# A change to a kernel

A Trainium2 kernel in raw Bass for eight cores. Each change is traced through the code before it is run; then its result is given, and at the end why.

## The inputs

From the reference program:

~~~python
D_MODEL = 2048
BATCH = 4
SEQ = 2048
DEPTH = 2
POOL_WIDTH = D_MODEL // 2
POOL_GROUPS = 4
POOL_GROUP_DIM = POOL_WIDTH // POOL_GROUPS
POOL_WINDOWS = (2, 4, 8, 16)
RWKV_WIDTH = D_MODEL // 2
RWKV_HEAD_DIM = 64
RWKV_HEADS = RWKV_WIDTH // RWKV_HEAD_DIM
DECAY_LORA = 64
AAA_LORA = 64
MV_LORA = 32
RMS_EPS = 1e-6
LNX_EPS = 64e-5
N_SHIFT_COLS = 4 * RWKV_WIDTH + DECAY_LORA + AAA_LORA
N_IN = 2 * POOL_WIDTH + N_SHIFT_COLS + 2 * D_MODEL
def setup_inputs(seed: int = 0) -> dict:
    key = jax.random.key(seed)
    ks = jax.random.split(key, 32)
    f32 = jnp.float32
    nrm = lambda k, shape, s: jax.random.normal(k, shape, f32) * s
    L, Lm = DEPTH, DEPTH - 1
    H, N = RWKV_HEADS, RWKV_HEAD_DIM
    return {
        "x": nrm(ks[0], (BATCH, SEQ, D_MODEL), 1.0),
        "c": nrm(ks[1], (BATCH, D_MODEL), 1.0),
        "w_ada": nrm(ks[2], (L, D_MODEL, 3 * D_MODEL), D_MODEL ** -0.5),
        "b_ada": nrm(ks[3], (L, 3 * D_MODEL), 0.02),
        "g_pre": 1.0 + nrm(ks[4], (L, D_MODEL), 0.05),
        "w_in": nrm(ks[5], (L, D_MODEL, N_IN), D_MODEL ** -0.5),
        "w_pool": nrm(ks[6], (L, POOL_GROUPS, POOL_GROUP_DIM, POOL_GROUP_DIM), POOL_GROUP_DIM ** -0.5),
        "pool_scale": jax.random.uniform(ks[7], (L, POOL_WIDTH), f32, 0.5, 1.5),
        "mu_shift": jax.random.uniform(ks[8], (L, N_SHIFT_COLS), f32, 0.0, 1.0),
        "w_decay_up": nrm(ks[9], (L, DECAY_LORA, RWKV_WIDTH), DECAY_LORA ** -0.5),
        "w0": jax.random.uniform(ks[10], (L, RWKV_WIDTH), f32, -3.0, 1.0),
        "w_aaa_up": nrm(ks[11], (L, AAA_LORA, RWKV_WIDTH), AAA_LORA ** -0.5),
        "a0": nrm(ks[12], (L, RWKV_WIDTH), 0.5),
        "w_mv_down": nrm(ks[13], (Lm, D_MODEL, MV_LORA), D_MODEL ** -0.5),
        "mu_mv": jax.random.uniform(ks[14], (Lm, MV_LORA), f32, 0.0, 1.0),
        "w_mv_up": nrm(ks[15], (Lm, MV_LORA, RWKV_WIDTH), MV_LORA ** -0.5),
        "mv0": nrm(ks[16], (Lm, RWKV_WIDTH), 0.5),
        "k_k": 0.85 + nrm(ks[17], (L, RWKV_WIDTH), 0.05),
        "k_a": 1.0 + nrm(ks[18], (L, RWKV_WIDTH), 0.05),
        "r_k": nrm(ks[19], (L, H, N), 0.1),
        "lnx_g": 1.0 + nrm(ks[20], (L, RWKV_WIDTH), 0.05),
        "lnx_b": nrm(ks[21], (L, RWKV_WIDTH), 0.02),
        "w_br_a": nrm(ks[22], (L, POOL_WIDTH, D_MODEL), POOL_WIDTH ** -0.5),
        "w_br_b": nrm(ks[23], (L, RWKV_WIDTH, D_MODEL), RWKV_WIDTH ** -0.5),
        "w_out": nrm(ks[24], (L, D_MODEL, D_MODEL), D_MODEL ** -0.5),
        "g_post": 1.0 + nrm(ks[25], (L, D_MODEL), 0.05),
    }
~~~

## The kernel

This version passes the check below. Parts that the changes do not touch are left out, as marked.

~~~python
import numpy as np
import concourse.bass as bass
import concourse.mybir as mybir
from concourse.bass_utils import run_bass_kernel_spmd
F32 = mybir.dt.float32
BF16 = mybir.dt.bfloat16
I32 = mybir.dt.int32
AF = mybir.ActivationFunctionType
ALU = mybir.AluOpType
AX = mybir.AxisListType
D = 2048
NT = 2048
# ... lines 13 to 17 left out
LNX_EPS = 64e-5
W = 512
NPR = 8
NSI = 4 * NPR
U0, ZA0, R0, K0, V0, Z0, LO0, GA0 = 0, 1024, 2048, 3072, 4096, 5120, 6144, 6272
CG_PRE, CPSC, CMU, CMU_LO, CMU_MV = 0, 16, 24, 56, 57
CW0, CA0, CMV0, CKK, CKA, CRK, CLG, CLB = 58, 66, 74, 82, 90, 98, 106, 114
# ... lines 25 to 27 left out
DHW, DHA, DHMV, DKA2, DOKA, DHKK, DNKK, DHPS = 34, 42, 50, 58, 66, 74, 82, 90
# ... lines 29 to 31 left out
HSZ = 32768
NPT = 20
# ... lines 34 to 46 left out
    def up(self, name, *label, by=1):
        n = self.total.get(name, 0) + by
        self.total[name] = n
        assert (name,) + label not in self.now, (name, label)
        self.now[(name,) + label] = n
        return self.handle(name), by
    def dma(self, name, *label):
        return self.up(name, *label, by=16)
    def at(self, name, *label):
        if self.counts is None:
            return self.handle(name), 1
        return self.handle(name), self.counts[(name,) + label]
    def so_far(self, name):
        return self.handle(name), self.total[name]
class Ring:
# ... lines 62 to 73 left out
    def ap(self, *label):
        return self.aps[self.where[label] % len(self.aps)]
    def free(self, *label):
        return self.sig.handle("%s%d" % (self.name, self.where[label] % len(self.aps))), 1
# ... lines 78 to 80 left out
class Eng:
# ... lines 82 to 85 left out
    def wait_ge(self, sem, val):
        if val <= 0 or self.had.get(sem.name, 0) >= val:
            return
        self.had[sem.name] = val
        if self.held is not None:
            self.e.wait_ge(*self.held)
            self.held = None
        if ATTACH:
            self.held = (sem, val)
        else:
            self.e.wait_ge(sem, val)
# ... lines 97 to 105 left out
    def mm(self, out, lhsT, rhs, start=True, stop=True):
        return self._on(self.e.matmul(out, lhsT, rhs, start=start, stop=stop))
    def tr(self, out, in_, ident):
        return self._on(self.e.transpose(out, in_, ident))
    def act(self, out, in_, func, bias=None, scale=1.0, accum=None):
        kw = {}
        if bias is not None:
            kw["bias"] = bias
        if accum is not None:
            kw["accum_out"] = accum
        return self._on(self.e.activation(out=out, in_=in_, func=func, scale=scale, **kw))
    def copy(self, out, in_, scale=1.0):
        return self.act(out, in_, AF.Copy, scale=scale)
    def tt(self, out, a, b, op):
        return self._on(self.e.tensor_tensor(out=out, in0=a, in1=b, op=op))
    def ts1(self, out, a, s, op):
        return self._on(self.e.tensor_single_scalar(out=out, in_=a, scalar=s, op=op))
    def ts2(self, out, a, s1, s2, op0, op1):
        return self._on(self.e.tensor_scalar(out=out, in0=a, scalar1=s1, scalar2=s2, op0=op0, op1=op1))
    def stt(self, out, a, s, b, op0, op1):
        return self._on(self.e.scalar_tensor_tensor(out=out, in0=a, scalar=s, in1=b, op0=op0, op1=op1))
    def cp(self, out, in_):
        return self._on(self.e.tensor_copy(out=out, in_=in_))
# ... lines 129 to 167 left out
def is_full(l, tb):
    return l == 0 or tb >= 2
# ... lines 170 to 172 left out
def pseq(l, si, ni):
    p, tb = divmod(si, 4)
    return 4 * si + ni if l == 0 else 12 * p + (0, 2, 4, 8)[tb] + ni
# ... lines 176 to 194 left out
        for tb in (range(4) if l == 0 else (2, 3)):
# ... lines 196 to 202 left out
    p, tb = divmod(si, 4)
# ... lines 204 to 253 left out
def emit(nc, counts):
    S = Signals(nc, counts)
    up, dm, at = S.up, S.dma, S.at
# ... lines 257 to 287 left out
    ident = sb("ident", [128, 128], BF16)
# ... lines 289 to 293 left out
    bd1 = sb("bd1", [128, 128], BF16)
    bdm = sb("bdm", [128, 128], BF16)
    sel1 = sb("sel1", [128, 2], BF16)
    selm = sb("selm", [128, 2], BF16)
    selb = sb("selb", [128, 4, 128], BF16)
# ... lines 299 to 312 left out
    FA, FB = pF[:, 0:512], pF[:, 512:1024]
    FC = nc.alloc_psum_tensor("pFC", [128, 512], F32).ap()
    BU = nc.alloc_psum_tensor("pBU", [128, 512], F32).ap()
    BY = nc.alloc_psum_tensor("pBY", [128, 512], F32).ap()
    FCb = FC.bitcast(BF16)
    FCu = FC.rearrange("p (u x) -> p u x", x=64)
# ... lines 319 to 325 stand in the diff
    def un(h, c):
        return h * 4 + c // 2
    def halfs(c):
        return slice((c % 2) * 64, (c % 2) * 64 + 64)
    def hds(h):
        return slice(h * 64, h * 64 + 64)
    def v3(x):
        return x.rearrange("p (c t) -> p c t", t=64)
    def col(l, c):
        return cols[l][:, c:c + 1]
    def dc(l, c):
        return dcs[l][:, c:c + 1]
# ... lines 338 to 345 left out
    class Ph0:
        A.reset(0)
        hT = big[:, 0:HSZ].rearrange("p (a b) -> p a b", b=NT)
# ... lines 349 to 371 left out
        e.act(thc, cT, AF.Tanh, scale=0.5).then_inc(*up("act_setup", "thc"))
# ... lines 373 to 420 left out
    def newton_dve(e, ev, lab, v, ti, nb):
# ... lines 422 to 424 left out
        def own(step):
            e.wait_ge(*at(ev, "newton", step, *lab))
# ... lines 427 to 511 left out
        for tb in range(4):
            mod(e, 0, Ph0.hT, tb, "act")
    def gsc_dve(e, l):
        e.stt(gsc, modc[l][:, 16:32], 1.0, cols[l][:, CG_PRE:CG_PRE + 16], ALU.add, ALU.mult).then_inc(*up("dve_setup", "gsc", l))
    def ph0_dve(e):
# ... lines 517 to 522 left out
        e.tt(modc[0][:, 0:32], BU[:, 0:32], cols[0][:, CB_ADA:CB_ADA + 32], ALU.add).then_inc(*up("dve_setup", "modc0"))
        e.wait_ge(*at("dve_setup", "modc0"))
        gsc_dve(e, 0)
        e.wait_ge(*at("dve_setup", "gsc", 0))
        for tb in range(4):
            mod(e, 0, Ph0.hT, tb, "dve")
    class Main:
        def __init__(m, l, hT, off):
# ... lines 531 to 537 stand in the diff
            A.reset(off)
            T = A.take
            m.pw = [T([128, 16, 128], BF16) for _ in range(4)]
            m.pl0 = 0 if l == 0 else HF
            m.plb = [T([128, NT - m.pl0], BF16) for _ in range(2)]
# ... lines 543 to 558 left out
            m.z2 = [T([128, W], F32) for _ in range(m.nb)]
            m.wl = [T([128, 8], F32) for _ in range(4)]
            m.Wt = T([128, 8, 65], F32)
            m.ktt, m.vtk = ([T([128, 4, 128], BF16) for _ in range(2)] for _ in range(2))
            m.BR = [T([128, 8, 128], BF16).rearrange("p u (a t) -> p u a t", a=2) for _ in range(2)]
            m.AX, m.AP = (T([128, 8, 128], BF16).rearrange("p u (a t) -> p u a t", a=2) for _ in range(2))
            m.mRK = [T([128, 8, 64], BF16) for _ in range(2)]
            m.Mt = T([128, 8, 128], BF16)
# ... lines 567 to 573 stand in the diff
            m.f_y = T([128, W], F32)
            m.yb, m.bxB = (T([128, W], BF16) for _ in range(2))
            m.yo = [T([128, W], BF16) for _ in range(2)]
            m.vt = T([128, 3, 8], F32)
            m.n2 = T([128, 8], F32)
            m.hlE, m.hlB, m.hTE, m.hTB = (T([128, 128], BF16) for _ in range(4))
# ... lines 580 to 596 left out
    def tsl(tb):
        return slice(tb * W, (tb + 1) * W)
# ... lines 599 to 629 left out
        for tb in range(4):
# ... lines 631 to 654 left out
        for tb in range(4):
# ... lines 656 to 683 left out
        for tb in range(4):
# ... lines 685 to 701 left out
        kind, i, a, b, tb = g[:5]
# ... lines 703 to 733 left out
    def dense_pool(e, m, g):
        l = m.l
        kind, i, a, b, tb, _, last = g
# ... lines 737 to 745 left out
    def evict_act(e, m, g):
        l = m.l
        lab = kind, i, a, b, tb = g[:5]
        H = m.ring.ap(*lab)
# ... lines 750 to 781 left out
    def evict_dve(e, m, g):
        l = m.l
        lab = kind, i, a, b, tb = g[:5]
        H = m.ring.ap(*lab)
# ... lines 786 to 824 left out
        p, tb = divmod(k, 4)
# ... lines 826 to 838 left out
    def pool_dve(e, m, lab):
        l = m.l
        kind, i, a, b, tb = lab
# ... lines 842 to 844 left out
        cur, n, sh, lo = m.ub, 0, 1, 1
        e.wait_ge(*m.last_pool(lab))
        while sh < wwin:
            nb = bufs[n % 2]
# ... lines 849 to 866 left out
    def store_sp(e, m, g):
# ... lines 868 to 873 left out
        elif kind == "w":
# ... lines 875 to 877 left out
            e.dma(yabT[dt * 128:(dt + 1) * 128, tsl(tb)], m.st[n % 2]).then_inc(*dm("s_st%d" % (n % 2), l, n))
    def add_labels(m):
# ... lines 880 to 888 left out
        def last_zq(n):
            g = sts[n - 1]
            return m.ring.emptied(*g) if g[0] == "w" else (S.handle("dve_D"), 0)
        def last_ub(lab):
            n = [u[1:] for u in us].index(lab[1:])
            return at("dve_D", l, *us[n - 1]) if n else (S.handle("dve_D"), 0)
# ... lines 895 to 921 stand in the diff
        p, tb = divmod(k, 4)
        full = is_full(l, tb)
        ps_ = slice(p * 128, (p + 1) * 128)
        ar = m.ar[k % 2]
        def u(*s):
            return up("pe_E", l, *s, k)
        if j == 1:
# ... lines 929 to 966 stand in the diff
            e.wait_ge(*at("act_E", l, "vb", k))
            e.wait_ge(*at("dve_E", l, "kt", k))
            Hb = H.bitcast(BF16)
            for b in range(4):
                e.tr(Hb[:, b * 128:(b + 1) * 128], m.kt[:, b * 128:(b + 1) * 128], ident)
                i = e.tr(Hb[:, 512 + b * 128:512 + (b + 1) * 128], m.vb[:, b * 128:(b + 1) * 128], ident)
            i.then_inc(*u("T1"))
        elif j == 17:
            H, was = m.ring.take("T2", k)
            e.wait_ge(*was)
            e.wait_ge(*at("dve_E", l, "bt", k))
            Hb = H.bitcast(BF16)
# ... lines 979 to 982 left out
    def e_act(e, m, k, j):
        l = m.l
        p, tb = divmod(k, 4)
        full = is_full(l, tb)
        q = k % 2
        def u(*s):
            return up("act_E", l, *s, k)
        def y_done():
            if k >= 2:
                e.wait_ge(*at("pe_B", l, "S", 7, k - 2))
                if is_full(l, (k - 2) % 4):
                    e.wait_ge(*at("pe_B", l, "y", k - 2))
        if j == 0:
            e.wait_ge(*at("dve_P", l, pseq(l, k, 0)))
            if k >= 1:
                e.wait_ge(*at("pe_E", l, "ss", k - 1))
            e.act(m.bxE[0], m.f[0], AF.Square, scale=col(l, CKK + p)).then_inc(*u("kk2"))
        elif j == 1:
            e.wait_ge(*at("pe_E", l, "w", k))
            if k >= 1 and is_full(l, (k - 1) % 4):
# ... lines 1003 to 1014 stand in the diff
                e.wait_ge(*at("dve_L", l, "one"))
            e.act(m.Wt[:, :, 1:65], v3(m.S_), AF.Exp, scale=-C0).then_inc(*u("W"))
            if k >= 3:
                e.wait_ge(*at("dve_B", l, "G", 7, k - 3))
            e.act(m.wl[k % 4], v3(m.S_)[:, :, 63], AF.Exp, scale=-C0).then_inc(*u("wl"))
            e.wait_ge(*at("act_E", l, "wl", k))
# ... lines 1021 to 1027 stand in the diff
                e.wait_ge(*at("pe_E", l, "T1", k - 1))
            e.copy(m.vb, m.fv[k % 2]).then_inc(*u("vb"))
            if full:
                e.wait_ge(*at("dve_P", l, pseq(l, k, 3)))
                e.wait_ge(*at("dve_E", l, "S", k))
                e.act(m.sg, m.f[3], AF.Tanh, scale=0.5).then_inc(*u("tz"))
        elif j == 15:
            Hb = m.ring.ap("T1", k).bitcast(BF16)
            e.wait_ge(*at("pe_E", l, "T1", k))
            y_done()
            e.copy(m.ktt[q].rearrange("p b x -> p (b x)"), Hb[:, 0:512])
            e.copy(m.vtk[q].rearrange("p b x -> p (b x)"), Hb[:, 512:1024]).then_inc(*m.ring.free("T1", k))
        elif j == 17:
            Hb = m.ring.ap("T2", k).bitcast(BF16)
            e.wait_ge(*at("pe_E", l, "T2", k))
# ... lines 1043 to 1048 left out
    def e_dve(e, m, k, j):
        l = m.l
        p, tb = divmod(k, 4)
        full = is_full(l, tb)
        ar = m.ar[k % 2]
        at_, rt = v3(ar[:, 0, :]), v3(ar[:, 1, :])
        def u(*s):
            return up("dve_E", l, *s, k)
        def own(*s):
            e.wait_ge(*at("dve_E", l, *s, k))
        if j == 2:
            e.wait_ge(*at("act_E", l, "low", k))
            e.ts2(m.sg, m.sg, 0.5, 0.5, ALU.mult, ALU.add).then_inc(*u("sig"))
        elif j == 3:
            own("sig")
            if k >= 1:
                e.wait_ge(*at("dve_E", l, "bt", k - 1))
            e.scan(m.S_, smask, m.sg).then_inc(*u("S"))
        elif j == 4:
            e.wait_ge(*at("act_E", l, "loa", k))
            if k >= 1:
                e.wait_ge(*at("dve_E", l, "rk" if is_full(l, (k - 1) % 4) else "kt", k - 1))
# ... lines 1071 to 1093 stand in the diff
            if k >= 1:
                e.wait_ge(*at("pe_E", l, "tr", k - 1))
# ... lines 1096 to 1128 stand in the diff
                e.wait_ge(*at("pe_F", l, 1, k - 1))
# ... lines 1130 to 1148 stand in the diff
        ps_ = slice(p * 128, (p + 1) * 128)
        if j == 0 and l == 0:
            e.wait_ge(*at("dve_P", l, pseq(l, k, 1)))
            e.dma(vfT[ps_, tsl(tb)], m.fv[k % 2]).then_inc(*dm("s_vf%d" % (k % 2), k))
        elif j == 0 and l == 1:
            if k >= 1:
                e.wait_ge(*at("dve_E", l, "v", k - 1))
            e.dma(m.vfb, vfT[ps_, tsl(tb)]).then_inc(*dm("l_vf", k))
    def f_pe(e, m, k, n):
        l = m.l
        full = is_full(l, k % 4)
# ... lines 1160 to 1162 left out
        def u():
            return up("pe_F", l, n, k)
# ... lines 1165 to 1174 left out
        elif n == 1:
# ... lines 1176 to 1178 left out
            for (h, c) in u2:
                u_, hv = un(h, c), halfs(c)
                i = e.mm(FCu[hv, u_, :], m.NP[0][hv, u_, 0, :], idx64[hv, :])
            i.then_inc(*u())
        elif n <= 7:
# ... lines 1184 to 1194 left out
            if s < 5:
                for (h, c) in u2:
                    u_, hv = un(h, c), halfs(c)
                    e.mm(FCu[hv, u_, :], NPa[hv, u_, 0, :], M[hv, u_, :])
            for (h, c) in u2:
                u_, hv = un(h, c), halfs(c)
# ... lines 1201 to 1207 left out
            if s == 0:
                for (h, c) in u2:
                    u_, hv = un(h, c), halfs(c)
                    i = e.mm(Fu[hv, u_, 64:128], m.mAK[hv, u_, :], m.vtk[q][hv, c // 2, h * 64:(h + 1) * 64])
            i.then_inc(*u())
        elif n == 8:
            e.wait_ge(*at("dve_F", l, "mP", k))
            e.wait_ge(*m.ring.emptied("T2", k))
            for (h, c) in u2:
                u_, hv = un(h, c), halfs(c)
                i = e.mm(Fu[hv, u_, :], m.mP[hv, u_, :], m.AX[hv, u_, :, :])
            i.then_inc(*u())
        else:
            e.wait_ge(*at("act_F", l, "AP", k))
            for (h, c) in u2:
                u_, hv = un(h, c), halfs(c)
# ... lines 1224 to 1228 left out
        def u(*s):
            return up("act_F", l, *s, k)
# ... lines 1231 to 1253 left out
    def f_dve(e, m, k, n):
        l = m.l
        full = is_full(l, k % 4)
# ... lines 1257 to 1259 left out
        def u(*s):
            return up("dve_F", l, *s, k)
# ... lines 1262 to 1285 left out
        elif n == 7:
            e.wait_ge(*at("dve_F", l, "P", 4, k))
            if k >= 1:
                e.wait_ge(*at("pe_F", l, 8, k - 1))
            e.tt(m.mP, Fu[:, :, 64:128], m.NP[1][:, :, 1, :], ALU.add).then_inc(*u("mP"))
        elif n == 9 and full:
            e.wait_ge(*at("act_F", l, "Mt", k))
            e.wait_ge(*at("dve_E", l, "rt", k))
            if k >= 1 and is_full(l, (k - 1) % 4):
                e.wait_ge(*at("pe_B", l, "y", k - 1))
            e.tt(m.R2.rearrange("p (cc par) x -> p par cc x", par=2), Fm[:, :, :, 64:128],
                 m.ar[q][:, 1, :].rearrange("p (cc par x) -> p par cc x", par=2, x=64), ALU.add).then_inc(*u("R2"))
    def b_pe(e, m, k, j):
        l = m.l
        tb = k % 4
        full = is_full(l, tb)
        q = k % 2
        if j < 16 and j % 2 == 0:
# ... lines 1304 to 1316 stand in the diff
            for h in range(2):
# ... lines 1318 to 1328 stand in the diff
        full = is_full(l, tb)
        if j < 16 and j % 2 == 0:
            c = j // 2
# ... lines 1332 to 1357 stand in the diff
            for b in range(4):
                i = e.mm(H[:, b * 128:(b + 1) * 128], selb[:, b, :], m.hTB)
            i.then_inc(*up("pe_B", l, "bc", k))
    def b_act(e, m, k, j):
        l = m.l
        tb = k % 4
        full = is_full(l, tb)
        if j < 16 and j % 2 == 1:
            c = j // 2
            e.wait_ge(*at("dve_B", l, "G", c, k))
# ... lines 1368 to 1374 stand in the diff
            e.copy(m.yb, BY).then_inc(*up("act_B", l, "yb", k))
            if k >= 1 and is_full(l, (k - 1) % 4):
                e.wait_ge(*at("dve_B", l, "yo", k - 1))
            e.copy(m.f_y, BY).then_inc(*up("act_B", l, "fy", k))
        elif full and j == 16:
            e.wait_ge(*at("dve_B", l, "yc", k))
            if k >= 1 and is_full(l, (k - 1) % 4):
                e.wait_ge(*at("pe_B", l, "var", k - 1))
            e.act(m.bxB, m.f_y, AF.Square).then_inc(*up("act_B", l, "sq", k))
    def b_dve(e, m, k, j):
        l = m.l
        p, tb = divmod(k, 4)
        full = is_full(l, tb)
        def u(*s):
            return up("dve_B", l, *s, k)
        def own(*s):
            e.wait_ge(*at("dve_B", l, *s, k))
        if j < 16 and j % 2 == 0:
# ... lines 1393 to 1395 left out
            if c == 0 and tb == 0:
                if k >= 1:
                    e.wait_ge(*at("dve_B", l, "G", 7, k - 1))
                if k >= 1:
                    e.wait_ge(*at("act_B", l, "H", 6, k - 1))
                    e.wait_ge(*at("dve_B", l, "Hb", 6, k - 1))
                e.cp(m.G, BU[:, 0:64]).then_inc(*u("G", c))
            else:
                if c > 0:
                    wprev = wl[:, c - 1:c]
                    e.wait_ge(*at("act_B", l, "H", c - 1, k))
                else:
                    wprev = m.wcm if tb == 2 else m.wl[(k - 1) % 4][:, 7:8]
                    e.wait_ge(*at("act_B", l, "H", 7, k - 1))
                kb, cb = (k, c - 1) if c > 0 else (k - 1, 7)
                if hb_made(l, kb % 4, cb):
                    e.wait_ge(*at("dve_B", l, "Hb", cb, kb))
                e.stt(m.G, m.G, wprev, BU[:, 0:64], ALU.mult, ALU.add).then_inc(*u("G", c))
            if c == 6 and tb == 1:
# ... lines 1415 to 1427 stand in the diff
                e.wait_ge(*at("pe_B", l, "tr", k - 1))
# ... lines 1429 to 1443 stand in the diff
        def u(*s):
# ... lines 1445 to 1451 stand in the diff
            own("o2")
            y_ = k % 2
            if k >= 2 and is_full(l, (k - 2) % 4):
                e.wait_ge(*at("s_yo%d" % y_, l, k - 2))
            elif k >= 4 and l == 1:
                e.wait_ge(*at("s_yo%d" % y_, l, k - 4))
            e.stt(m.yo[y_], m.f_y, 0.5, m.z2[k % m.nb], ALU.mult, ALU.mult).then_inc(*u("yo"))
    def hb_made(l, tb, c):
        return is_full(l, tb) if c < 7 else tb < 3 and is_full(l, tb + 1)
    def b2_dve(e, m, k, j):
        l = m.l
        tb = k % 4
        if j < 16 and j % 2 == 1:
            c = j // 2
            if hb_made(l, tb, c):
# ... lines 1467 to 1475 stand in the diff
        y = m.vt[:, 1, :]
        l = m.l
        def d(step):
            return up("dve_B", l, ("newton", step), k)
        def own(step):
            e.wait_ge(*at("dve_B", l, ("newton", step), k))
        e.ts1(ti, v.bitcast(I32), 1, ALU.logical_shift_right).then_inc(*d("s"))
        own("s")
        e.ts2(ti, ti, -1.0, MAGIC, ALU.mult, ALU.add).then_inc(*d("y0"))
        own("y0")
        for i in range(3):
            e.tt(nb, v, y, ALU.mult).then_inc(*d(("a", i)))
            own(("a", i))
            e.stt(nb, nb, -0.5, y, ALU.mult, ALU.mult).then_inc(*d(("b", i)))
            own(("b", i))
            e.stt(y, nb, 1.5, y, ALU.add, ALU.mult).then_inc(*d(("c", i)))
            own(("c", i))
# ... lines 1493 to 1499 stand in the diff
        before = m.slots[k - 1][1][NPT] if j == 0 and k > 0 else []
        return before + m.slots[k][1][j]
    def main_pe(e, m):
        prelude_pe(e, m)
        for k in range(NSI + 2):
            for j in range(NPT):
                if k >= 2:
                    b_pe(e, m, k - 2, j)
                if 1 <= k <= NSI and j % 2 == 0:
                    f_pe(e, m, k - 1, j // 2)
                if k >= 2:
# ... lines 1511 to 1518 stand in the diff
            for j in range(NPT):
                if k >= 2:
                    b_act(e, m, k - 2, j)
                if 1 <= k <= NSI and j % 2 == 0:
                    f_act(e, m, k - 1, j // 2)
                if k < NSI and j % 2 == 1:
# ... lines 1525 to 1531 left out
    def main_dve(e, m):
        prelude_dve(e, m)
        for k in range(NSI + 2):
            for j in range(NPT):
# ... lines 1536 to 1538 left out
                if k >= 3:
                    b3_dve(e, m, k - 3, j)
                if 1 <= k <= NSI and j % 2 == 0:
                    f_dve(e, m, k - 1, j // 2)
                if k < NSI and j % 2 == 1:
                    e_dve(e, m, k, j)
                for g in ready(m, k, j):
                    if g[0] not in ("Pc", "c"):
# ... lines 1547 to 1553 stand in the diff
    def main_pool(e, m, mg):
        prelude_pool(e, m)
        for k in range(NSI + 2):
            for j in range(NPT + 1):
                for g in m.slots[k][1][j]:
                    dense_pool(e, m, g)
            if k == NSI - 2:
                for ni in range(4):
                    e.wait_ge(*at("pe_D", m.l, "P", NSI - 1, NPR - 1, ni, 3))
# ... lines 1563 to 1565 left out
    def main_sp(e, m, mg):
        l = m.l
        for k in range(NSI + 2):
            for j in range(NPT):
                for g in ready(m, k, j):
                    store_sp(e, m, g)
                if k < NSI:
                    e_sp(e, m, k, j)
                if k >= 3:
                    b_sp(e, m, k - 3, j)
        e.wait_ge(*at("pe_D", l, *m.last_group))
        for q in range(2):
            e.wait_ge(*S.so_far("s_st%d" % q))
# ... lines 1579 to 1585 stand in the diff
        if l == 0:
            e.wait_ge(*S.so_far("s_vf0"))
            e.wait_ge(*S.so_far("s_vf1"))
    def load_y(e, mg, tb):
        for hf in range(2):
            src = yabT[hf * HF:(hf + 1) * HF, tsl(tb)].rearrange("(kt p) t -> p kt t", p=128)
# ... lines 1592 to 1654 left out
        for it, (cgp, tb, cb) in enumerate(m.its):
# ... lines 1656 to 1669 left out
        for it, (cgp, tb, cb) in enumerate(m.its):
# ... lines 1671 to 1681 left out
        for it, (cgp, tb, cb) in enumerate(m.its):
# ... lines 1683 to 1755 left out
    def out_dve(e, m):
# ... lines 1757 to 1760 left out
        for n_, t in enumerate(m.tts):
            nq = m.nq
            def u(*s):
                return up("dve_O", l, *s, n_)
            def own(*s):
                e.wait_ge(*at("dve_O", l, *s, n_))
# ... lines 1767 to 1930 left out
    for core in range(8):
# ... lines 1932 to 1944 left out
~~~

## The check

Each version is built for the chip and then run in the instruction-level simulator with its race detector on. The run must end, and the outputs must be finite and agree with the reference within bounds. A version can fail by a data race, a semaphore race, a deadlock, NaN or inf, wrong values, a read of memory that it has not written, or a refusal by the build. The simulator fills memory that was never written with NaN and refuses most reads of bytes that still belong to an earlier tile. The race detector takes semaphore waits and drains, with what follows from them, as order. Queue order serves between TensorE's matmuls and transposes, except in the row-tile case below; on another engine it does not order a compute instruction's write after an earlier compute instruction's read, whatever the distance. It also counts as data races, when nothing orders them, two engines on one PSUM bank and 32-partition quadrant, reads included; two matmuls from different row tiles of one tiling mode into one bank and quadrant; and two Pool instructions in which different Q7 cores both read or both write the same 16 partitions, the cores being counted from each operand's start partition. A wait on an engine's compute instruction covers its earlier compute instructions. Most reads of SBUF or PSUM bytes last written under another tensor's name are refused, padding included.

## Change 1, to the kernel above

~~~diff
--- before.py
+++ after.py
@@ -319,7 +319,7 @@
     Fu = pF.rearrange("p (u x) -> p u x", x=128)
     Fx = pF.rearrange("p (h c x) -> p h c x", h=2, x=128)
     Fm = pF.rearrange("p (par cc x) -> p par cc x", par=2, x=128)
-    BUb = BU.bitcast(BF16)
+    BYb = BY.bitcast(BF16)
     bks6 = [pb[0], pb[1], pb[2], FA, FB, FC]
     units = [(h, c) for c in range(8) for h in range(2)]
     u2 = [(h, c) for cc in range(4) for h in range(2) for c in (2 * cc, 2 * cc + 1)]
@@ -531,7 +531,7 @@
             m.l, m.hT = l, hT
             m.slots = slots(l)
             m.u_item = {it[1:]: n for n, it in enumerate(filler_items(l)) if it[0] == "u"}
-            m.bu_before = small_bank(l)
+            m.bu_before, m.by_before = small_banks(l)
             m.last_group = [g for g in filler_groups(l) if g[0] == "g"][-1][:5]
             m.ring = Ring(S, "bank%d_" % l, pb)
             m.st_seq = {}
@@ -567,7 +567,7 @@
             m.R2, m.mP, m.mAK = (T([128, 8, 64], BF16) for _ in range(3))
             m.NP = [T([128, 8, 128], BF16).rearrange("p u (a t) -> p u a t", a=2) for _ in range(2)]
             m.mM = [T([128, 8, 64], BF16) for _ in range(2)]
-            m.Hb = [T([128, 128], BF16) for _ in range(2)]
+            m.Hb = T([128, 9, 128], BF16)
             m.Hc = [T([128, 64], BF16) for _ in range(2)]
             m.G = T([128, 64], F32)
             m.bt, m.kt, m.vb = (T([128, W], BF16) for _ in range(3))
@@ -895,27 +895,29 @@
         def w_label(a, b, tb):
             return [g for g in sts if g[0] == "w" and g[2:] == (a, b, tb)][0][1:]
         m.last_tD, m.last_zq, m.last_ub, m.last_pool, m.w_label = last_tD, last_zq, last_ub, last_ub, w_label
-    def small_bank(l):
-        uses = []
+    def small_banks(l):
+        bu, by = [], []
         for K in range(NSI + 2):
-            u = []
+            u, y = [], []
             k = K - 2
             if k >= 0:
                 u += [(2 * c, "dve_B", (l, "G", c, k)) for c in range(8)]
                 if is_full(l, k % 4):
-                    u += [(15, "dve_B", (l, "yc", k)), (17, "dve_B", (l, "v0", k)), (18, "dve_B", (l, "hT", k))]
+                    u.append((16, "dve_B", (l, "yc", k)))
+                    y += [(14, "act_B", (l, "fy", k)), (17, "dve_B", (l, "v0", k)), (19, "dve_B", (l, "hT", k))]
             if K < NSI:
-                u += [(1, "act_E", (l, "low", K)), (3, "act_E", (l, "loa", K)), (7, "dve_E", (l, "n2m", K)),
-                      (9, "dve_E", (l, "hT", K)), (11, "dve_E", (l, "tb", K))]
+                y += [(1, "act_E", (l, "low", K)), (2, "act_E", (l, "loa", K)), (5, "dve_E", (l, "n2m", K)),
+                      (7, "dve_E", (l, "hT", K)), (9, "dve_E", (l, "tb", K))]
                 if l == 1:
-                    u.append((5, "act_E", (l, "tmv", K)))
+                    y.append((4, "act_E", (l, "tmv", K)))
                 if is_full(l, K % 4):
-                    u.append((13, "dve_E", (l, "bon", K)))
-            uses += [(K,) + x for x in sorted(u)]
-        return {b[:2]: a[2:] for a, b in zip(uses, uses[1:])}
-    def bu_wait(e, m, K, j):
-        if (K, j) in m.bu_before:
-            sem, label = m.bu_before[(K, j)]
+                    y.append((11, "dve_E", (l, "bon", K)))
+            bu += [(K,) + x for x in sorted(u)]
+            by += [(K,) + x for x in sorted(y)]
+        return [{b[:2]: a[2:] for a, b in zip(x, x[1:])} for x in (bu, by)]
+    def small_wait(e, before, K, j):
+        if (K, j) in before:
+            sem, label = before[(K, j)]
             e.wait_ge(*at(sem, *label))
     def e_pe(e, m, k, j):
         l = m.l
@@ -929,38 +931,38 @@
             if k == 0:
                 e.wait_ge(*at("l_lw", l, 1))
                 e.wait_ge(*at("act_L", l, "tw", 3))
-            bu_wait(e, m, k, j)
-            e.mm(BU, m.lw[hds(0), ps_], m.tw[hds(0), tsl(tb)]).then_inc(*u("w"))
-        elif j == 3:
-            bu_wait(e, m, k, j)
-            e.mm(BU, m.lw[hds(1), ps_], m.tw[hds(1), tsl(tb)]).then_inc(*u("a"))
-        elif j == 5 and l == 1:
+            small_wait(e, m.by_before, k, j)
+            e.mm(BY, m.lw[hds(0), ps_], m.tw[hds(0), tsl(tb)]).then_inc(*u("w"))
+        elif j == 2:
+            small_wait(e, m.by_before, k, j)
+            e.mm(BY, m.lw[hds(1), ps_], m.tw[hds(1), tsl(tb)]).then_inc(*u("a"))
+        elif j == 4 and l == 1:
             q = slice(tb * 32, tb * 32 + 32)
             if k == 0:
                 e.wait_ge(*at("l_wmvu", 3))
                 e.wait_ge(*m.ring.emptied("mv2"))
-            bu_wait(e, m, k, j)
-            e.mm(BU, m.wmvu[q, ps_], m.mv4[q, :]).then_inc(*u("mv"))
+            small_wait(e, m.by_before, k, j)
+            e.mm(BY, m.wmvu[q, ps_], m.mv4[q, :]).then_inc(*u("mv"))
+        elif j == 5:
+            e.wait_ge(*at("act_E", l, "kk2", k))
+            small_wait(e, m.by_before, k, j)
+            for b in range(4):
+                i = e.mm(BY[:, 2 * b:2 * b + 2], m.bxE[0][:, b * 128:(b + 1) * 128], sel1)
+            i.then_inc(*u("ss"))
         elif j == 7:
-            e.wait_ge(*at("act_E", l, "kk2", k))
-            bu_wait(e, m, k, j)
+            e.wait_ge(*at("dve_E", l, "lo", k))
+            small_wait(e, m.by_before, k, j)
+            e.tr(BYb[:, 0:128], m.hlE, ident).then_inc(*u("tr"))
+        elif j == 9:
+            e.wait_ge(*at("dve_E", l, "hT", k))
+            small_wait(e, m.by_before, k, j)
             for b in range(4):
-                i = e.mm(BU[:, 2 * b:2 * b + 2], m.bxE[0][:, b * 128:(b + 1) * 128], sel1)
-            i.then_inc(*u("ss"))
-        elif j == 9:
-            e.wait_ge(*at("dve_E", l, "lo", k))
-            bu_wait(e, m, k, j)
-            e.tr(BUb[:, 0:128], m.hlE, ident).then_inc(*u("tr"))
-        elif j == 11:
-            e.wait_ge(*at("dve_E", l, "hT", k))
-            bu_wait(e, m, k, j)
-            for b in range(4):
-                i = e.mm(BU[:, b * 128:(b + 1) * 128], selb[:, b, :], m.hTE)
+                i = e.mm(BY[:, b * 128:(b + 1) * 128], selb[:, b, :], m.hTE)
             i.then_inc(*u("bc"))
-        elif j == 13 and full:
+        elif j == 11 and full:
             e.wait_ge(*at("dve_E", l, "rk", k))
-            bu_wait(e, m, k, j)
-            e.mm(BU, bd1, m.bxE[1]).then_inc(*u("bon"))
+            small_wait(e, m.by_before, k, j)
+            e.mm(BY, bd1, m.bxE[1]).then_inc(*u("bon"))
         elif j == 15:
             H, was = m.ring.take("T1", k)
             e.wait_ge(*was)
@@ -1003,12 +1005,12 @@
                 e.wait_ge(*at("dve_E", l, "z2", k - 1))
             elif k >= 1:
                 e.wait_ge(*at("dve_E", l, "v" if l == 1 else "S", k - 1))
-            e.act(m.sg, BU, AF.Tanh, bias=dc(l, DHW + p), scale=0.5).then_inc(*u("low"))
-        elif j == 3:
+            e.act(m.sg, BY, AF.Tanh, bias=dc(l, DHW + p), scale=0.5).then_inc(*u("low"))
+        elif j == 2:
             e.wait_ge(*at("pe_E", l, "a", k))
             if k >= 1:
                 e.wait_ge(*at("dve_E", l, "bt", k - 1))
-            e.act(m.tha, BU, AF.Tanh, bias=dc(l, DHA + p), scale=0.5).then_inc(*u("loa"))
+            e.act(m.tha, BY, AF.Tanh, bias=dc(l, DHA + p), scale=0.5).then_inc(*u("loa"))
         elif j == 4:
             e.wait_ge(*at("dve_E", l, "S", k))
             if k == 0:
@@ -1021,7 +1023,7 @@
             e.act(m.S_, m.S_, AF.Exp, scale=C0).then_inc(*u("Wi"))
         elif j == 5 and l == 1:
             e.wait_ge(*at("pe_E", l, "mv", k))
-            e.act(m.sg, BU, AF.Tanh, bias=dc(l, DHMV + p), scale=0.5).then_inc(*u("tmv"))
+            e.act(m.sg, BY, AF.Tanh, bias=dc(l, DHMV + p), scale=0.5).then_inc(*u("tmv"))
         elif j == 8:
             e.wait_ge(*(at("dve_E", l, "v", k) if l == 1 else at("dve_P", l, pseq(l, k, 1))))
             if k >= 1:
@@ -1071,23 +1073,21 @@
             e.ts2(m.kmod, m.tha, dc(l, DKA2 + p), dc(l, DOKA + p), ALU.mult, ALU.add).then_inc(*u("km0"))
             e.wait_ge(*at("dve_P", l, pseq(l, k, 0)))
             own("km0")
+            e.tt(m.kmod, m.kmod, m.f[0], ALU.mult).then_inc(*u("km"))
             e.stt(m.tha, m.tha, 1.0, m.f[0], ALU.add, ALU.mult).then_inc(*u("ka"))
             if l == 1:
                 e.wait_ge(*at("l_vf", k))
                 e.wait_ge(*at("dve_P", l, pseq(l, k, 1)))
                 e.tt(m.vfb, m.vfb, m.fv[k % 2], ALU.subtract).then_inc(*u("v0"))
         elif j == 5:
-            own("km0")
-            e.tt(m.kmod, m.kmod, m.f[0], ALU.mult).then_inc(*u("km"))
             e.wait_ge(*at("act_E", l, "W", k))
             if k >= 1:
                 e.wait_ge(*at("pe_E", l, "T2", k - 1))
             if k >= 2:
                 e.wait_ge(*at("pe_F", l, 1, k - 2))
             e.stt(at_, v3(m.f[0]), dc(l, DNKK + p), m.Wt[:, :, 0:64], ALU.mult, ALU.mult).then_inc(*u("at"))
-        elif j == 7:
             e.wait_ge(*at("pe_E", l, "ss", k))
-            e.ts1(m.n2, BU[:, 0:8], 1e-24, ALU.max).then_inc(*u("n2m"))
+            e.ts1(m.n2, BY[:, 0:8], 1e-24, ALU.max).then_inc(*u("n2m"))
             own("n2m")
             e.recip(m.n2, m.n2).then_inc(*u("n2"))
             own("n2")
@@ -1096,33 +1096,22 @@
             e.cp(m.hlE[:, 0:8], m.n2).then_inc(*u("hi"))
             own("hi")
             e.tt(m.hlE[:, 8:16], m.n2, m.hlE[:, 0:8], ALU.subtract).then_inc(*u("lo"))
+        elif j == 6 and full:
+            e.wait_ge(*at("dve_P", l, pseq(l, k, 2)))
+            if k >= 2 and is_full(l, (k - 2) % 4):
+                e.wait_ge(*at("dve_F", l, "R2", k - 2))
+            e.tt(rt, v3(m.f[2]), m.Wt[:, :, 1:65], ALU.mult).then_inc(*u("rt"))
+        elif j == 7:
+            e.wait_ge(*at("pe_E", l, "tr", k))
+            if k >= 1:
+                e.wait_ge(*at("pe_E", l, "bc", k - 1))
+            e.cp(m.hTE, BYb[:, 0:128]).then_inc(*u("hT"))
             if l == 1:
                 e.wait_ge(*at("act_E", l, "tmv", k))
                 own("v0")
                 e.stt(m.vfb, m.sg, 1.0, m.vfb, ALU.add, ALU.mult).then_inc(*u("v1"))
                 own("v1")
                 e.stt(m.fv[k % 2], m.vfb, 0.5, m.fv[k % 2], ALU.mult, ALU.add).then_inc(*u("v"))
-        elif j == 6 and full:
-            e.wait_ge(*at("dve_P", l, pseq(l, k, 2)))
-            if k >= 2 and is_full(l, (k - 2) % 4):
-                e.wait_ge(*at("dve_F", l, "R2", k - 2))
-            e.tt(rt, v3(m.f[2]), m.Wt[:, :, 1:65], ALU.mult).then_inc(*u("rt"))
-        elif j == 9:
-            e.wait_ge(*at("pe_E", l, "tr", k))
-            if k >= 1:
-                e.wait_ge(*at("pe_E", l, "bc", k - 1))
-            e.cp(m.hTE, BUb[:, 0:128]).then_inc(*u("hT"))
-            if full:
-                e.wait_ge(*at("act_E", l, "tz", k))
-                if k >= m.nb and is_full(l, (k - m.nb) % 4):
-                    e.wait_ge(*at("dve_B", l, "yo", k - m.nb))
-                e.stt(m.z2[k % m.nb], m.sg, 1.0, m.f[3], ALU.add, ALU.mult).then_inc(*u("z2"))
-        elif j == 10:
-            if full:
-                if k >= 1 and is_full(l, (k - 1) % 4):
-                    e.wait_ge(*at("pe_E", l, "bon", k - 1))
-                own("km")
-                e.stt(m.bxE[1], m.f[2], col(l, CRK + p), m.kmod, ALU.mult, ALU.mult).then_inc(*u("rk"))
         elif j == 8:
             e.wait_ge(*at("act_E", l, "Wi", k))
             if k >= 1:
@@ -1130,19 +1119,30 @@
                 e.wait_ge(*at("pe_E", l, "T1", k - 1))
             own("km")
             e.tt(m.kt, m.kmod, m.S_, ALU.mult).then_inc(*u("kt"))
-        elif j == 11:
+            if full:
+                if k >= 1 and is_full(l, (k - 1) % 4):
+                    e.wait_ge(*at("pe_E", l, "bon", k - 1))
+                own("km")
+                e.stt(m.bxE[1], m.f[2], col(l, CRK + p), m.kmod, ALU.mult, ALU.mult).then_inc(*u("rk"))
+        elif j == 10:
+            if full:
+                e.wait_ge(*at("act_E", l, "tz", k))
+                if k >= m.nb and is_full(l, (k - m.nb) % 4):
+                    e.wait_ge(*at("dve_B", l, "yo", k - m.nb))
+                e.stt(m.z2[k % m.nb], m.sg, 1.0, m.f[3], ALU.add, ALU.mult).then_inc(*u("z2"))
+        elif j == 9:
             e.wait_ge(*at("pe_E", l, "bc", k))
             own("ka")
-            e.tt(m.tha, m.tha, BU, ALU.mult).then_inc(*u("tb"))
+            e.tt(m.tha, m.tha, BY, ALU.mult).then_inc(*u("tb"))
             own("tb")
             if k >= 1:
                 e.wait_ge(*at("pe_F", l, 0, k - 1))
             e.stt(m.bt, m.tha, dc(l, DHKK + p), m.S_, ALU.mult, ALU.mult).then_inc(*u("bt"))
-        elif j == 13 and full:
+        elif j == 11 and full:
             e.wait_ge(*at("pe_E", l, "bon", k))
             if k >= m.nb and is_full(l, (k - m.nb) % 4):
                 e.wait_ge(*at("dve_B", l, "o2", k - m.nb))
-            e.tt(m.bon[k % m.nb], BU, m.fv[k % 2], ALU.mult).then_inc(*u("bon"))
+            e.tt(m.bon[k % m.nb], BY, m.fv[k % 2], ALU.mult).then_inc(*u("bon"))
     def e_sp(e, m, k, j):
         l = m.l
         p, tb = divmod(k, 4)
@@ -1304,13 +1304,9 @@
             c = j // 2
             hv, b = halfs(c), c // 2
             last = tb == 0 and c == 0
-            bu_wait(e, m, k + 2, j)
+            small_wait(e, m.bu_before, k + 2, j)
             if c == 0:
                 e.wait_ge(*at("act_F", l, "Mt", k))
-                if full:
-                    e.wait_ge(*at("dve_F", l, "R2", k))
-                    if k >= 1 and is_full(l, (k - 1) % 4):
-                        e.wait_ge(*at("act_B", l, "fy", k - 1))
             hc = [slice(h * 64, h * 64 + 64) for h in range(2)]
             for h in range(2):
                 e.mm(BU[hds(h), 0:64], m.ktt[q][hv, b, hc[h]], m.vtk[q][hv, b, hc[h]], True, False)
@@ -1318,11 +1314,24 @@
                 i = e.mm(BU[hds(h), 0:64], m.BR[q][hv, un(h, c), 0, :], m.AP[hv, un(h, c), 1, :], False, last)
             if last:
                 i.then_inc(*up("pe_B", l, "S", c, k))
-            if full:
-                for h in range(2):
-                    e.mm(BY[hds(h), c * 64:(c + 1) * 64], m.vtk[q][hv, b, hc[h]], m.mRK[q][hv, un(h, c), :], True, False)
-                for h in range(2):
-                    e.mm(BY[hds(h), c * 64:(c + 1) * 64], m.AP[hv, un(h, c), 1, :], m.BR[q][hv, un(h, c), 1, :], False, last)
+            if full and c == 7:
+                e.wait_ge(*at("dve_F", l, "R2", k))
+                small_wait(e, m.by_before, k + 2, j)
+                y_parts(e, m, k, 0).then_inc(*up("pe_B", l, "y0", k))
+        elif full and j == 15:
+            e.wait_ge(*at("pe_B", l, "y0", k))
+            y_parts(e, m, k, 1)
+    def y_parts(e, m, k, par):
+        q = k % 2
+        for c in range(par, 8, 2):
+            hv, b = halfs(c), c // 2
+            for h in range(2):
+                e.mm(BY[hds(h), c * 64:(c + 1) * 64], m.vtk[q][hv, b, h * 64:h * 64 + 64], m.mRK[q][hv, un(h, c), :], c == 0, False)
+            for h in range(2):
+                i = e.mm(BY[hds(h), c * 64:(c + 1) * 64], m.AP[hv, un(h, c), 1, :], m.BR[q][hv, un(h, c), 1, :], False, False)
+        return i
+    def hb_at(k, c):
+        return c if c > 0 else 8 * (k % 2)
     def b2_pe(e, m, k, j):
         l = m.l
         tb = k % 4
@@ -1332,26 +1341,29 @@
             if tb > 0 or c > 0:
                 e.wait_ge(*(at("act_B", l, "H", c - 1, k) if c > 0 else at("act_B", l, "H", 7, k - 1)))
                 e.mm(BU[:, 0:64], m.Mt[:, c, :], m.Hc[c % 2], False, True).then_inc(*up("pe_B", l, "S", c, k))
-                if full:
-                    e.wait_ge(*(at("dve_B", l, "Hb", c - 1, k) if c > 0 else at("dve_B", l, "Hb", 7, k - 1)))
-                    i = e.mm(BY[:, c * 64:(c + 1) * 64], m.Hb[c % 2], m.R2[:, c, :], False, True)
-                    if c == 7:
-                        i.then_inc(*up("pe_B", l, "y", k))
         elif full and j == 15:
+            kb, cb = (k, 6)
+            e.wait_ge(*at("dve_B", l, "Hb", cb, kb))
+            for c in range(1 if tb == 0 else 0, 8):
+                i = e.mm(BY[:, c * 64:(c + 1) * 64], m.Hb[:, hb_at(k, c), :], m.R2[:, c, :], False, c == 7)
+            i.then_inc(*up("pe_B", l, "y", k))
+        elif full and j == 16:
             e.wait_ge(*at("act_B", l, "yb", k))
-            bu_wait(e, m, k + 2, j)
+            small_wait(e, m.bu_before, k + 2, j)
             e.mm(BU, bdm, m.yb).then_inc(*up("pe_B", l, "mean", k))
         elif full and j == 17:
             e.wait_ge(*at("act_B", l, "sq", k))
-            bu_wait(e, m, k + 2, j)
+            small_wait(e, m.by_before, k + 2, j)
             for b in range(4):
-                i = e.mm(BU[:, 2 * b:2 * b + 2], m.bxB[:, b * 128:(b + 1) * 128], selm)
+                i = e.mm(BY[:, 2 * b:2 * b + 2], m.bxB[:, b * 128:(b + 1) * 128], selm)
             i.then_inc(*up("pe_B", l, "var", k))
-        elif full and j == 18:
+        elif full and j == 19:
             e.wait_ge(*at("dve_B", l, "lo", k))
-            bu_wait(e, m, k + 2, j)
-            e.tr(BUb[:, 0:128], m.hlB, ident).then_inc(*up("pe_B", l, "tr", k))
-        elif full and j == 19:
+            small_wait(e, m.by_before, k + 2, j)
+            e.tr(BYb[:, 0:128], m.hlB, ident).then_inc(*up("pe_B", l, "tr", k))
+    def b3_pe(e, m, k, j):
+        l = m.l
+        if is_full(l, k % 4) and j == 1:
             H, was = m.ring.take("bc", k)
             e.wait_ge(*was)
             e.wait_ge(*at("dve_B", l, "hT", k))
@@ -1368,7 +1380,7 @@
             if c < 7 or tb < 3:
                 w_ = m.wcm if (tb, c) == (1, 7) else m.wl[k % 4][:, c:c + 1]
                 e.copy(m.Hc[(c + 1) % 2], m.G, scale=w_).then_inc(*up("act_B", l, "H", c, k))
-        if full and j == 14:
+        if full and j == 15:
             e.wait_ge(*at("pe_B", l, "y", k))
             if k >= 1 and is_full(l, (k - 1) % 4):
                 e.wait_ge(*at("pe_B", l, "mean", k - 1))
@@ -1415,13 +1427,13 @@
                 e.wait_ge(*at("act_E", l, "wl", k))
                 e.ts1(m.wcm, wl[:, 7:8], msk, ALU.mult).then_inc(*u("wcm"))
                 own("wcm")
-        elif full and j == 15:
+        elif full and j == 16:
             e.wait_ge(*at("pe_B", l, "mean", k))
             e.wait_ge(*at("act_B", l, "fy", k))
             e.tt(m.f_y, m.f_y, BU, ALU.subtract).then_inc(*u("yc"))
         elif full and j == 17:
             e.wait_ge(*at("pe_B", l, "var", k))
-            e.ts1(m.vt[:, 0, :], BU[:, 0:8], LNX_EPS, ALU.add).then_inc(*u("v0"))
+            e.ts1(m.vt[:, 0, :], BY[:, 0:8], LNX_EPS, ALU.add).then_inc(*u("v0"))
             own("v0")
             newton_b(e, m, k)
             if k >= 1 and is_full(l, (k - 1) % 4):
@@ -1429,15 +1441,11 @@
             e.cp(m.hlB[:, 0:8], m.vt[:, 1, :]).then_inc(*u("hi"))
             own("hi")
             e.tt(m.hlB[:, 8:16], m.vt[:, 1, :], m.hlB[:, 0:8], ALU.subtract).then_inc(*u("lo"))
-        elif full and j == 18:
+        elif full and j == 19:
             e.wait_ge(*at("pe_B", l, "tr", k))
             if k >= 1 and is_full(l, (k - 1) % 4):
                 e.wait_ge(*at("pe_B", l, "bc", k - 1))
-            e.cp(m.hTB, BUb[:, 0:128]).then_inc(*u("hT"))
-        elif full and j == 19:
-            e.wait_ge(*at("pe_B", l, "bc", k))
-            e.wait_ge(*at("act_B", l, "sq", k))
-            e.stt(m.f_y, m.f_y, col(l, CLG + p), m.ring.ap("bc", k), ALU.mult, ALU.mult).then_inc(*m.ring.free("bc", k))
+            e.cp(m.hTB, BYb[:, 0:128]).then_inc(*u("hT"))
     def b3_dve(e, m, k, j):
         l = m.l
         p, tb = divmod(k, 4)
@@ -1445,7 +1453,10 @@
             return up("dve_B", l, *s, k)
         def own(*s):
             e.wait_ge(*at("dve_B", l, *s, k))
-        if j == 1 and is_full(l, tb):
+        if j == 3 and is_full(l, tb):
+            e.wait_ge(*at("pe_B", l, "bc", k))
+            e.wait_ge(*at("act_B", l, "sq", k))
+            e.stt(m.f_y, m.f_y, col(l, CLG + p), m.ring.ap("bc", k), ALU.mult, ALU.mult).then_inc(*m.ring.free("bc", k))
             e.wait_ge(*m.ring.emptied("bc", k))
             e.wait_ge(*at("dve_E", l, "bon", k))
             e.stt(m.f_y, m.f_y, col(l, CLB + p), m.bon[k % m.nb], ALU.add, ALU.add).then_inc(*u("o2"))
@@ -1467,9 +1478,9 @@
                 w_ = m.wcm if (tb, c) == (1, 7) else m.wl[k % 4][:, c:c + 1]
                 e.wait_ge(*at("act_E", l, "wl", k))
                 e.wait_ge(*at("dve_B", l, "G", c, k))
-                if is_full(l, tb) and c >= 1:
-                    e.wait_ge(*at("pe_B", l, "S", c, k))
-                e.stt(m.Hb[(c + 1) % 2].rearrange("p (h x) -> p h x", h=2), m.G.unsqueeze(1).to_broadcast([128, 2, 64]), w_,
+                if k >= 1 and is_full(l, (k - 1) % 4):
+                    e.wait_ge(*at("pe_B", l, "y", k - 1))
+                e.stt(m.Hb[:, c + 1 if c < 7 else hb_at(k + 1, 0), :].rearrange("p (h x) -> p h x", h=2), m.G.unsqueeze(1).to_broadcast([128, 2, 64]), w_,
                       bd1.rearrange("p (h x) -> p h x", h=2), ALU.mult, ALU.mult).then_inc(*up("dve_B", l, "Hb", c, k))
     def newton_b(e, m, k):
         v, ti, nb = m.vt[:, 0, :], m.vt[:, 1, :].bitcast(I32), m.vt[:, 2, :]
@@ -1493,7 +1504,7 @@
     def b_sp(e, m, k, j):
         l = m.l
         p, tb = divmod(k, 4)
-        if j == 3 and is_full(l, tb):
+        if j == 5 and is_full(l, tb):
             e.wait_ge(*at("dve_B", l, "yo", k))
             e.dma(yabT[HF + p * 128:HF + (p + 1) * 128, tsl(tb)], m.yo[k % 2]).then_inc(*dm("s_yo%d" % (k % 2), l, k))
     def ready(m, k, j):
@@ -1511,8 +1522,11 @@
                     b2_pe(e, m, k - 2, j)
                 if k < NSI:
                     e_pe(e, m, k, j)
+                if k >= 3:
+                    b3_pe(e, m, k - 3, j)
                 for g, h in m.slots[k][0][j]:
                     dense_pe(e, m, g, h)
+        b3_pe(e, m, NSI - 1, 1)
     def main_act(e, m):
         prelude_act(e, m)
         for k in range(NSI + 2):
@@ -1547,7 +1561,7 @@
                         evict_dve(e, m, g)
                 if k < NSI and j % 2 == 0:
                     e_dve(e, m, k, j)
-        b3_dve(e, m, NSI - 1, 1)
+        b3_dve(e, m, NSI - 1, 3)
         for g in m.slots[-1][1][NPT]:
             if g[0] not in ("Pc", "c"):
                 evict_dve(e, m, g)
@@ -1579,7 +1593,7 @@
             e.wait_ge(*S.so_far("s_yo%d" % q))
         for tb in mg.tbs[:-1]:
             load_y(e, mg, tb)
-        b_sp(e, m, NSI - 1, 3)
+        b_sp(e, m, NSI - 1, 5)
         for q in range(2):
             e.wait_ge(*S.so_far("s_yo%d" % q))
         load_y(e, mg, 3)
~~~

### Trace

1. The diff, hunk by hunk.
 - `BUb` becomes `BYb`, the bf16 view of bank BY.
 - `small_bank` becomes `small_banks`, giving `m.bu_before` and `m.by_before`. `bu_wait` becomes `small_wait`.
 - `m.Hb` goes from two `[128,128]` tiles to one `[128, 9, 128]` tile, 512 to 2304 bytes per partition.
 - `e_pe`/`e_act`/`e_dve`: the small E matmuls move from BU to BY and to earlier slots (1, 2, 4, 5, 7, 9, 11). km, rk, z2, n2 and hT move with them.
 - `b_pe`/`b2_pe`: the y matmuls are batched at j = 14 and 15, with new label `y0`. mean stays on BU (j=16); var and tr go to BY (17, 19).
 - `b3_pe` is new. bc and its DVE reader move to the next K (j=1 and j=3), the store to j=5, and the tail calls follow.

2. BY order in one full trip K. The uses are 1 w, 2 a, 4 mv (l=1), 5 ss, 7 tr, 9 bc, 11 bon, 14 y, 17 var, 19 tr. Every j is unique, so the keys do not collide. `zip(x, x[1:])` gives each use the reader of the one before:
 - j=2 waits `low`.
 - j=5 waits `tmv` or `loa`.
 - j=7 waits `n2m`, j=9 `hT`, j=11 `tb`, and j=14 the E `bon`.
 - j=17 waits `fy`, j=19 `v0`, and the next K's j=1 the B `hT`.

 `yb` also reads BY, but `fy` follows it on ACT and a wait on a compute instruction covers its engine's earlier compute instructions. For l=1, tb=0 or 1, the lists skip the non-full entries by the same tests as the emitters. K=0, j=1 has no entry; users of BY before Main are in left-out lines.

3. BU order: c=0..7 at even j, then mean at 16. `small_wait(e, m.bu_before, k + 2, 16)` waits `G 7`, and the next trip's j=0 waits `yc`, the only reader of mean. No read of BU is left without a wait.

4. Do the y matmuls from two row halves collide in BY? `y_parts(.., 0)` takes c=0,2,4,6 with `halfs(c)` = rows 0-63; par 1 takes rows 64-127. Between them stands `e.wait_ge(*at("pe_B", l, "y0", k))`, on the last matmul of par 0. The block in `b2_pe` contracts 128 rows, a different tiling mode. w (rows 0-63) and a (rows 64-127) are separated by `low`, which waited for w. No conflict.

5. Written-bits of y. `start` is `c == 0`, issued once for h=0 (partitions 0-63) and once for h=1 (64-127). By the Trainium skill's PSUM page, each clears the bits of the whole bank over the quadrants it writes. Columns of c=1..7 then find clear bits: the vtk matmul overwrites and sets, the AP matmul adds, and the R2 matmul adds. No later start falls inside the group. `stop` is only on c=7, and the same page says the last flag has no observable effect. The sums are right, and for tb=0 `range(1, 8)` leaves out c=0, as the old code did.

6. Hb slots. `b2_dve` for c writes slot c+1, and c=7 writes `hb_at(k+1, 0)`, which is 0 or 8 by parity. At k=1, y reads slot 8 (from k=0, c=7) and slots 1..7 (from k=1, c=0..6). PE waits `Hb 6` of k, which covers all earlier ones. Write after read: slots 1..7 were last read by y of k-1, and slot `hb_at(k+1,0)` by y of k-1 or an earlier y; the wait is `pe_B y k-1`. In l=1 at tb=1, c=7, k-1 is not full; the slot's last reader is y of k-3. DVE has since issued `yc` of k-3 and k-2, each behind `act_B fy`, which follows y. That closes too. All 128 columns are written through `bd1`, so no unwritten byte is read.

7. The y matmuls of par 1 now come after `S 7`, so waits on `S 7` alone no longer cover them. Which writers matter?
 - vtk and ktt: `y_done` waits S 7 and also `y` when full.
 - AP is a single buffer, rewritten for k+1 from `pe_F 8` (j=16); its f_act lines are left out. ACT at j=15 has already met `pe_B y k` before `yb`, and f_act at j=16 follows it in issue.
 - BR and mRK are two-deep. If BR is refilled at e_act j=17, that too follows the j=15 wait; mRK's next refill lies a trip later.
 - R2 waits `pe_B y k-1`.

 The wider read window is covered.

8. e_dve data. km moves to j=4 behind `own("km0")`; ka overwrites tha after the same wait, so km0's read is done. n2m at j=5 waits `ss`. The v chain at j=7 waits `tmv` and `v0`. sg is overwritten by tz only after `act` j=8 waits `v`. rk at j=8 has `own("km")`, f[2] behind the j=6 `dve_P` wait, and `bon k-1` for bxE[1]. The next kmod write waits `rk`, now later than `kt` in the same slot. bt at j=9 reads S_ after `Wi` was met at j=8. `low` of the next trip waits `z2`, still after `v`. The release of f[2] and f[3] is in left-out evictions; z2 is one slot later and rk two slots earlier. The printed lines do not decide whether an eviction leans on their old order.

9. Cycles inside a trip.
 - PE j=5 (l=1) needs `tmv` from ACT j=5, which needs mv from PE j=4. DVE j=5 needs ss.
 - ACT j=4 needs S from DVE j=3.
 - At the end: y (PE 15, needing Hb from DVE 13), yb/fy (ACT 15), mean (PE 16), yc (DVE 16), sq (ACT 16), var (PE 17), lo (DVE 17), tr (PE 19), hT (DVE 19), bc (PE 1 of the next K), DVE 3, store 5.

 Each edge goes forward or stays in a slot behind something issued earlier.

10. Ring bank of bc: it is taken at PE j=1 and freed at DVE j=3. A dense group reusing that bank must be the third take after it if the ring is pb[0..2]; DVE reaches j=3 needing only PE work up to j=2 plus due evictions. At the tail, `b3_pe(e, m, NSI - 1, 1)` takes a bank after the last dense groups, and DVE runs `b3_dve(.., 3)` before the last `[NPT]` evictions. A cycle needs one of those evictions to free exactly that bank, three takes back. The slot plan is left out; nothing printed shows that.

11. f_y, bon and z2 lifetimes. o2 moves from j=1 to j=3 of K=k+3. The writer of `bon[k % nb]` comes at j=11 and of z2 at j=10, later in that trip for nb = 3. fy of k+1 waits `yo k` at j=15, well after. hTB's refill waits `bc k-1`, met at j=1.

12. Space: Hb grows by 1792 bytes per partition; the arena total cannot be formed from the printed lines.

13. No fault is established. The riskiest new access is the batched y group, whose Hb, AP and BY use is closed by `y0`, `Hb 6`, the `fy` chain and `pe_B y k-1`. What remains open is the slot plan, the eviction releases of f[3], and space. The forecast is a pass.

Verdict before the run: it passes the check (chance of passing: 74 in 100).

### Result

The version passed the check. It also gave the right result on a Trainium2 chip.

## Why change 1 passed

A near version failed with a data race:

~~~text
PsumBankConflict: PSUM bank conflict (core 0): PE WRITE(pBY) and the earlier PE WRITE(pBY) both use PSUM bank 7, partitions 0-31, and nothing orders them: the earlier instruction is PE instruction #2057 and engine PE is only synchronized with PE instructions through #2022. PSUM collision: two Tensor Engine matmuls from different row tiles (stationary operands at SBUF partitions 0 and 64, tiling mode 64x64) write the same PSUM bank quadrant (partitions 0-63 and 0-63) without ordering. The PE array runs different row tiles of one tiling mode concurrently; on trn2 this is NRT error 1004 (PSUM_COLLISION) at 4 or more fp32 columns per matmul and silently wrong sums at 1-2 columns.
[cut]
~~~

From that version to this one:

~~~diff
--- before.py
+++ after.py
@@ -1318,6 +1318,7 @@
                 e.wait_ge(*at("dve_F", l, "R2", k))
                 small_wait(e, m.by_before, k + 2, j)
-                y_parts(e, m, k, 0)
+                y_parts(e, m, k, 0).then_inc(*up("pe_B", l, "y0", k))
         elif full and j == 15:
+            e.wait_ge(*at("pe_B", l, "y0", k))
             y_parts(e, m, k, 1)
     def y_parts(e, m, k, par):
@@ -1328,5 +1329,6 @@
                 e.mm(BY[hds(h), c * 64:(c + 1) * 64], m.vtk[q][hv, b, h * 64:h * 64 + 64], m.mRK[q][hv, un(h, c), :], c == 0, False)
             for h in range(2):
-                e.mm(BY[hds(h), c * 64:(c + 1) * 64], m.AP[hv, un(h, c), 1, :], m.BR[q][hv, un(h, c), 1, :], False, False)
+                i = e.mm(BY[hds(h), c * 64:(c + 1) * 64], m.AP[hv, un(h, c), 1, :], m.BR[q][hv, un(h, c), 1, :], False, False)
+        return i
     def hb_at(k, c):
         return c if c > 0 else 8 * (k % 2)
~~~

The easiest break is in bank BY. `y_parts` splits the units by parity: `for c in range(par, 8, 2)` with `hv, b = halfs(c), c // 2` gives stationary rows 0-63 for par 0 and rows 64-127 for par 1. Both halves write BY partitions 0-63 and 64-127 in 64-row tiles. The Trainium skill's PSUM page says that different row tiles may not use one bank at the same time and that software must synchronise them. TensorE queue order does not serve here.

The last par 0 matmul increments `y0`, and PE meets `e.wait_ge(*at("pe_B", l, "y0", k))` before par 1. A wait on a compute instruction covers its engine's earlier compute instructions, so all of par 0 is complete.

The near version lacks exactly that increment and wait. Its message names two PE writes to `pBY`, stationary operands at SBUF partitions 0 and 64, tiling mode 64x64, partitions 0-63 both times, with nothing ordering them. The message gives ids, not source lines, but of the printed writes of BY only those of `y_parts` have 64-row operands and 64-partition outputs (w and a write 128 partitions), and the added `y0` wait alone removes the fault. So the pair is a par 0 and a par 1 matmul of `y_parts`.

Batching also leaves one clearing start per partition half, `c == 0`, before all other y writes, so no later start drops a partial sum.

The trace in hindsight. The forecast was right, and step 4 decided it: it named the row-tile pair and the `y0` wait that the near version lacks. Step 5 closed the written bits and step 6 the nine Hb slots, with one gap.

Step 6 is false for l=1 at tb=2 in "slots 1..7 were last read by y of k-1". There k-1 is not full either, so no `pe_B y k-1` wait is emitted, and the last reader is y of k-3. The order through `yc` and `fy` that the step gives for tb=1 covers this case too.

Step 1 is false for w in "to earlier slots": w stays at j=1 and only changes bank.

Step 10 is false in "DVE reaches j=3 needing only PE work up to j=2 plus due evictions". At j=2 `b_dve` runs `G` for c=1, which also needs `act_B H 0` from ACT, and `e_dve` at j=2 waits `act_E low`.

Steps 7, 8, 10 and 12 rested partly on left-out lines: AP and mRK refills, evictions, the slot plan, the arena total. The pass settles for the simulator the doubts about f[3], the bc bank and space; the chip run gave the right result too.

To carry over. When matmuls of one tiling mode whose stationary operands start at different row halves are batched into one PSUM bank and the same quadrants, check for a completion wait or an explicit drain between the halves, since TensorE queue order does not separate row tiles of one tiling mode.
